# A change to a kernel

A Trainium2 kernel in raw Bass. Each change is traced through the code before it is run; then its result is given, and at the end why.

## The inputs

From the reference program:

~~~python
D_MODEL = 1024
BATCH = 1
SEQ = 1024
DEPTH = 1
CHUNK = 64
QUERY_BLOCK = 128
FOX_HEAD_DIM = 64
N_FOX_HEADS = (D_MODEL // 2) // FOX_HEAD_DIM
D_FOX = N_FOX_HEADS * FOX_HEAD_DIM
GDN_HEAD_DIM = 128
N_GDN_HEADS = (D_MODEL // 2) // GDN_HEAD_DIM
D_GDN = N_GDN_HEADS * GDN_HEAD_DIM
D_MIX = D_FOX + D_GDN
CONV_K = 4
D_FF = 4 * D_MODEL
EPS = 1e-6
PROJ_SIZES = (D_FOX, D_FOX, D_FOX, N_FOX_HEADS, D_GDN, D_GDN, D_GDN, N_GDN_HEADS, N_GDN_HEADS, D_GDN)
D_PROJ = sum(PROJ_SIZES)
kernel_name = "fox_gdn_hymba_sandwich_block"
_drawn_inputs = setup_inputs
def setup_inputs(seed: int = 0) -> dict:
    key = jax.random.key(seed)
    ks = jax.random.split(key, 16)
    f32 = jnp.float32
    def gain(k, n):
        return 1.0 + 0.1 * jax.random.normal(k, (n,), f32)
    x = jax.random.normal(ks[0], (BATCH, SEQ, D_MODEL), f32)
    pre_mix_norm = gain(ks[1], D_MODEL)
    w_in = jax.random.normal(ks[2], (D_MODEL, D_PROJ), f32) * D_MODEL ** -0.5
    fox_f_bias = 3.0 + 0.5 * jax.random.normal(ks[3], (N_FOX_HEADS,), f32)
    fox_out_norm = gain(ks[4], FOX_HEAD_DIM)
    gdn_conv_w = jax.random.normal(ks[5], (CONV_K, 3 * D_GDN), f32) * CONV_K ** -0.5
    gdn_a_log = jnp.log(jax.random.uniform(ks[6], (N_GDN_HEADS,), f32, 1.0, 16.0))
    dt = jnp.exp(jax.random.uniform(ks[7], (N_GDN_HEADS,), f32, np.log(1e-3), np.log(1e-1)))
    gdn_dt_bias = dt + jnp.log(-jnp.expm1(-dt))
    gdn_out_norm = gain(ks[8], GDN_HEAD_DIM)
    w_out = jax.random.normal(ks[9], (D_MIX, D_MODEL), f32) * D_MIX ** -0.5
    post_mix_norm = gain(ks[10], D_MODEL)
    pre_mlp_norm = gain(ks[11], D_MODEL)
    w_up = jax.random.normal(ks[12], (D_MODEL, D_FF), f32) * D_MODEL ** -0.5
    w_down = jax.random.normal(ks[13], (D_FF, D_MODEL), f32) * D_FF ** -0.5
    post_mlp_norm = gain(ks[14], D_MODEL)
    return {"x": x, "pre_mix_norm": pre_mix_norm, "w_in": w_in, "fox_f_bias": fox_f_bias,
            "fox_out_norm": fox_out_norm, "gdn_conv_w": gdn_conv_w, "gdn_a_log": gdn_a_log,
            "gdn_dt_bias": gdn_dt_bias, "gdn_out_norm": gdn_out_norm, "w_out": w_out,
            "post_mix_norm": post_mix_norm, "pre_mlp_norm": pre_mlp_norm, "w_up": w_up,
            "w_down": w_down, "post_mlp_norm": post_mlp_norm}
def setup_inputs(seed=0):
    import zlib
    import numpy as np
    out = dict(_drawn_inputs(seed))
    spreads = {}
    factors = {}
    for name, (base, spread) in spreads.items():
        noise = np.random.default_rng([zlib.crc32(name.encode()), seed]).standard_normal(out[name].shape)
        drawn = base * np.exp(spread * noise) if base else spread * noise
        out[name] = __import__('jax').numpy.asarray(drawn.astype(out[name].dtype))
    for name, factor in factors.items():
        out[name] = (out[name] * factor).astype(out[name].dtype)
    return out
~~~

## The kernel

This version passes the check below. Parts that the changes do not touch are left out, as marked.

~~~python
from contextlib import ExitStack
import itertools
import concourse.bass as bass
from concourse import mybir
F32 = mybir.dt.float32
F32R = mybir.dt.float32r
BF16 = mybir.dt.bfloat16
ALU = mybir.AluOpType
ACT = mybir.ActivationFunctionType
AX_X = mybir.AxisListType.X
P = 128
SEQ = 1024
D = 1024
KT = D // P
NT = SEQ // P
HALF = SEQ // 2
# ... lines 17 to 50 left out
HT = NT // 2
IDENT, DECAY_MASK, LEVEL_MASK = 0, 1, 2
N_CONST = 2 + LEVELS
def numbered(names):
    return {name: n + 1 for n, name in enumerate(names)}
# ... lines 56 to 75 left out
def list_prep(p):
# ... lines 77 to 102 left out
    for part in range(LANE_PARTS):
        to("dve", "lane", p, part)
# ... lines 105 to 227 left out
    before = [reader((p, w, g, l)) for w, l in {
        "X": [("TX", lev - 1)] * (lev > BASE), "TX": [("X", lev), ("XR", lev - 1)],
        "XR": [] if lev < BASE else [("TX", lev)] if lev < LEVELS - 1 else [("X", lev), ("XR", lev - 1)],
        "W": [("XR", LEVELS - 1), ("k", 0)], "U": [("XR", LEVELS - 1), ("v", 0)]}.get(what, [])]
    if what in ("fv", "z", "k", "q", "v"):
        before.append(("sp", "load", what, p))
    elif what in ("N", "A"):
        before += [("sp", "load", w, p) for w in ("k", "q")[:1 if what == "N" else 2]]
    elif (what, lev) in (("X", BASE), ("XR", BASE - 1)):
# ... lines 237 to 246 left out
        before = FOX_CHUNKS[max(FOX_CHUNK[(n, c)] - 1, 0)]
        return [("act", "exp", n)] + [(copied_by(*before), "copy") + before] * ((n, c) != (0, 0))
    if kind == "pv":
        before = [(copied_by(n, c), "copy", n, c), reader((FOX_TILES[n][0], "fv", 1, 0))]
# ... lines 251 to 253 left out
    before = [reader((n, w, c // HT, 0)) for w in "UA"] + [("pool", "qd", n), ("pool", "kd", (n, "k", 1, 0))]
# ... lines 255 to 265 left out
        before = norms_before("gdn", p - 2, 1) if what == "z" else last_state(p - 2) if what == "W" else []
# ... lines 267 to 302 left out
        before = [fill(*n)]
        if what == "v":
            before += [("pool", "power", (p, "k", g, 0))] + [fill(p - 1, "U", g, 0)] * (p >= 1)
        elif what in ("N", "A"):
# ... lines 307 to 317 left out
        before = FOX_TILES[n - 2][2] // 4
# ... lines 319 to 366 left out
    after, way = {key: [] for key in before}, {}
# ... lines 368 to 391 left out
    before = {key: follows(key) for key in keys}
# ... lines 393 to 407 left out
        for engine in ENGINES:
# ... lines 409 to 425 left out
def numbered_of(engine, *kinds):
    return numbered([item for item in ORDER[engine] if item[0] in kinds])
FILLS = [item[1] for item in ORDER["pe"] if item[0] == "fill"]
FILL = numbered(FILLS)
# ... lines 430 to 433 left out
TAIL = numbered(TAILS)
MEAN = numbered([item[1] for item in ORDER["dve"] if item[0] == "tail_mean"])
NORM_SUM = numbered_of("dve", "mean")
K_SCALE = numbered_of("dve", "scale")
FOX_RR = numbered([tail for tail in MEAN if tail[0] == "fox"])
NORMS = [item[1:] for item in ORDER["dve"] if item[0] == "tail_norm"]
NORM = numbered(NORMS)
# ... lines 441 to 445 left out
LATE_OUT = numbered(LATE_SCANS)
# ... lines 447 to 458 left out
IN_SPLIT_ORDER, IN_UP_ORDER = list(IN_BEFORE), list(IN_BEFORE)
# ... lines 460 to 462 left out
IN_UP, IN_SPLIT = numbered(IN_UP_ORDER), numbered(IN_SPLIT_ORDER)
def in_ring_of(f, i):
    if (f, i) in IN_BEFORE:
        return ("A", "X", "B", "A")[IN_BEFORE.index((f, i))]
# ... lines 467 to 482 left out
def in_c(f, what):
    return 5 * f + IN_C_ORDER.index(what) + 1
CONV_OPS = [(side, n, tap) for side in range(2) for n in range(2) for tap in range(1, TAPS)]
CONV_SHARE = ((0, 2), (2, 4), (4, 6), (6, 8), (8, 10), (10, 11), (11, 12))
def conv_count(f, done):
    return len(CONV_OPS) * CONV_PAIRS.index(f) + done
# ... lines 489 to 494 left out
def build(nc, x, pre_mix_norm, w_in, fox_f_bias, fox_out_norm, gdn_conv_w, gdn_a_log,
# ... lines 496 to 502 left out
    with ExitStack() as ctx:
# ... lines 504 to 510 left out
        HK = KT // 2
# ... lines 512 to 639 left out
        def tokens(n):
            return slice(HALO + n * HALF, HALO + (n + 1) * HALF)
# ... lines 642 to 744 left out
        I_S_ORDER = (5, 6, 7, 3)
        I_BT = numbered([(5, 0), (3, 0), (5, 1), (3, 1), (6, 0), (7, 0), (6, 1), (7, 1), (4, 2)])
        BT_PARTS = (slice(0, 3 * P), slice(3 * P, 4 * P), slice(0, 4 * P))
# ... lines 748 to 758 left out
        POST = numbered(POST_ORDER)
        def x_banks(t):
            return banks(6 if t % 2 == 0 else 2, 2)
        def i_bank(f, which):
            return banks(4 * (f % 2) + "abcd".index(which))
        def i_s_count(f, i):
            return 4 * f + I_S_ORDER.index(i) + 1
        def i_weights(f, i):
# ... lines 767 to 773 left out
            return i_s[:, I_S_ORDER.index(i), :, :]
# ... lines 775 to 808 left out
        h_raw = placed("h_raw", 77952, [P, KT, HALF])
        h_b22 = placed("h_b22", 94336, [P, HK, HALF])
        h_t1 = placed("h_t1", 102528, [P, HK, HALF])
# ... lines 812 to 824 left out
        bt_raw = {6: h_raw[:, 0:HK, :], 7: h_t3[:, :, :], 5: h_t1[:, :, :], 4: h_raw[:, HK:KT, :], 3: h_b22[:, :, :]}
# ... lines 826 to 830 left out
        s_w = placed("s_w", 135296, [P, 4, HK, P])
# ... lines 832 to 855 left out
        m_turned = sem("m_turned")
# ... lines 857 to 862 left out
        y_done = sem("y_done")
# ... lines 864 to 867 left out
        h2_raw_ready = sem("h2_raw_ready")
        h2_lo_ready = sem("h2_lo_ready")
        t1_ready = sem("t1_ready")
        t24_ready = sem("t24_ready")
        bt_hi_ready = sem("bt_hi_ready")
        bt_lo_ready = sem("bt_lo_ready")
        s_ready = sem("s_ready")
        u_hi_ready = sem("u_hi_ready")
        u_lo_ready = sem("u_lo_ready")
# ... lines 877 to 896 left out
            return banks(6, 2) if t == 1 else fox_s
        def out_banks(t):
            return banks(2 * (t % 2), 2)
        NPRE = 3
        BEFORE = [(0, 1), (1, 1), (0, 2), (1, 2), (2, 1), (2, 2)]
# ... lines 902 to 908 stand in the diff
        UP, SPLIT = numbered(UP_ORDER), numbered(SPLIT_ORDER)
        def ring_of(f, i):
            if (f, i) in BEFORE:
                return ("A", "X", "B")[BEFORE.index((f, i)) % 3]
            return {1: "A", 2: "B"}.get(i, i)
# ... lines 914 to 918 left out
        def splits_after(f, i):
            if f + 1 == FP:
                return ()
            count, target = SPLIT[(0, 3)], 0
            for g in range(f + 1):
                for j in up_turns(g):
                    count = max(count, target)
# ... lines 926 to 932 stand in the diff
            if f % 2 == 0 and not (first and f == 2):
                return f // 2 + 1
            return {1: 1, 2: 2}[f] if first else (f - 1) // 2 + 3
        def top_slot(f, first=False):
            return 1 if first and f == 2 else f % 2
        C_ORDER = ("u2", "u3", "c22", "c22r", "c21", "c21r", "c12", "c12r")
        def c_count(f, what):
# ... lines 940 to 948 stand in the diff
            if i == 1:
                return top[:, 0:HK, :]
            if i == 2:
                return top[:, HK:KT, :]
            if i == 4:
                return bot[:, HK:KT, :]
            return s_w[:, S_ORDER.index(i), :, :]
        def wait_up_weights(eng, f, i):
# ... lines 957 to 961 left out
            else:
                eng.wait_ge(s_ready, s_count(f, i))
# ... lines 964 to 975 left out
        def wd_wait(eng, quadrant, kf):
            j = [q == quadrant and a <= kf < b for q, a, b in WD_GROUPS].index(True)
# ... lines 978 to 996 left out
        def _(sp):
# ... lines 998 to 1050 left out
            def load_c(kind, h):
# ... lines 1052 to 1057 left out
                dst = c_raw[kind] if h else c_first[kind]
                sp.dma_start(dst[:, :], proj_dram[h, KIND_ROW["G" + kind.upper()], :, :]).then_inc(c_loaded[kind], 16)
# ... lines 1060 to 1139 left out
            def load_lanes(p):
                for g in range(2):
                    sp.wait_ge(dve_prep, DVE_PREP[("read", (p, "N", g, 0))])
                for b in range(NBLOCK):
                    rows = slice(BLOCK * b, BLOCK * (b + 1))
# ... lines 1145 to 1148 left out
            def store_lanes(p):
# ... lines 1150 to 1157 left out
                for b in range(NBLOCK):
                    rows = slice(BLOCK * b, BLOCK * (b + 1))
# ... lines 1160 to 1220 left out
            def load_pair(f):
                sp.wait_ge(s_ready, s_count(f - 2, 3))
# ... lines 1223 to 1225 left out
            def store_act(f, i):
# ... lines 1227 to 1233 left out
                else:
                    tile = s_act[i]
                    sp.wait_ge(act_sums, 4 * f + (7, 5, 6, 3).index(i) + 1)
# ... lines 1237 to 1262 left out
            sp.wait_ge(s_ready, 4 * FP)
# ... lines 1264 to 1270 left out
            for n in range(4, NSTEP):
# ... lines 1272 to 1279 left out
                if n == FP:
                    sp.wait_ge(s_ready, 4 * FP)
# ... lines 1282 to 1296 left out
        def _(act):
            def x_out(t):
                act.wait_ge(x_turned, t + 1)
                turned = x_banks(t).rearrange("p (k m) -> p k m", k=KT)
                if t < HT:
                    cols = slice(t * P, (t + 1) * P)
                    nc.scalar.activation(i_ba_hi[:, :, cols], turned, ACT.Copy).then_inc(x_hi, 1)
                    nc.scalar.activation(i_raw[:, :, cols], turned, ACT.Copy).then_inc(x_raw, 1)
                else:
                    cols = slice((t - HT) * P, (t - HT + 1) * P)
# ... lines 1307 to 1319 left out
            def bt_hi_part(i, part):
                cols = BT_PARTS[part]
                tiles = HT if part else HT - 1
                if i in (6, 4):
                    act.wait_ge(x_t24, 2 * tiles)
                elif i == 5:
                    act.wait_ge(x_t1, tiles)
                elif i == 7:
                    act.wait_ge(x_lo, HT + tiles)
                else:
                    act.wait_ge(x_raw, HT + tiles)
                if i == 7 and part == 0:
                    act.wait_ge(gate_w_lo_ready, 1)
                if i == 3 and part == 0:
                    act.wait_ge(x_normed, NT)
                nc.scalar.activation(i_bt_hi[i][:, :, cols], i_bt_raw[i][:, :, cols], ACT.Copy).then_inc(x_bt_hi, 1)
            def p1_out(f):
                after(act, f, 1)
                if f >= 3:
                    act.wait_ge(i_step, in_c(f - 3, "u2"))
                elif f == 2:
                    act.wait_ge(gate_dve, 4)
                    act.wait_ge(gate_act, 5)
                nc.scalar.activation(i_p1[f % 3][:, :], i_bank(f, "a"), ACT.Copy).then_inc(i_p1_copied, 1)
# ... lines 1344 to 1351 left out
            def c11_out(f):
                after(act, f, 2)
                side_free(f)
                nc.scalar.activation(o_top[f % 2][:, tokens(0)], i_bank(f, "a"), ACT.Copy).then_inc(i_c11_copied, 1)
# ... lines 1356 to 1382 left out
            for t in range(NT):
# ... lines 1384 to 1396 left out
                if t == 6:
                    i_hi(0, 2)
                    p1_out(0)
            x_out(NT - 2)
            i_hi(1, 2)
            p1_out(1)
            bt_hi_part(5, 0)
            bt_hi_part(3, 0)
            x_out(NT - 1)
            bt_hi_part(5, 1)
            bt_hi_part(3, 1)
            for part in range(2):
                for i in (6, 7):
                    bt_hi_part(i, part)
            i_hi(0, 6)
            i_hi(0, 7)
            c11_out(0)
            c11_out(1)
            bt_hi_part(4, 2)
# ... lines 1416 to 1472 left out
            def read(name):
                p, what, g, _ = name
                s, four = p % 2, slice(4 * g, 4 * g + 4)
# ... lines 1476 to 1481 left out
                dst = {"fv": v_tok[s][:, four, :], "z": z_tok[s][:, four, :],
# ... lines 1483 to 1494 left out
                nc.scalar.activation(dst, bank4(FILL[name] - 1), ACT.Copy).then_inc(act_prep, 1)
# ... lines 1496 to 1583 left out
            for f in range(NPAIR):
                for n, i in enumerate(in_turns(f)):
                    if i == 1:
                        p1_out(f)
                    elif i == 2:
                        c11_out(f)
# ... lines 1590 to 1614 left out
            def m_hi_part(t):
                act.wait_ge(m_turned, t + 1)
# ... lines 1617 to 1627 left out
            def h2_out(t):
                act.wait_ge(h2_turned, t + 1)
                if t < HT:
                    cols = slice(t * P, (t + 1) * P)
                    turned = banks(6, 2).rearrange("p (k m) -> p k m", k=KT)
                    nc.scalar.activation(ba_hi[:, :, cols], turned, ACT.Copy).then_inc(h2_hi_ready, 1)
                    nc.scalar.activation(h_raw[:, :, cols], turned, ACT.Copy).then_inc(h2_raw_ready, 1)
                else:
                    cols = slice((t - HT) * P, (t - HT + 1) * P)
                    nc.scalar.activation(h_b22[:, :, cols], banks(7).rearrange("p (k m) -> p k m", k=HK), ACT.Copy).then_inc(h2_raw_ready, 1)
            def up_hi(f, i):
                n, r = (f, i), ring_of(f, i)
                wait_up_weights(act, f, i)
                if RING_BEFORE[n] is not None:
                    act.wait_ge(up_done, UP[RING_BEFORE[n]])
                elif r == "A":
                    act.wait_ge(out_done, NT - 1)
                elif r in ("X", "B"):
                    act.wait_ge(out_done, NT)
                elif r == 6:
                    act.wait_ge(xn_stored[1], 16 * HT)
                    act.wait_ge(h2_normed, NT)
                elif r == 7:
                    act.wait_ge(h2_turned, NT)
                elif r == 5:
                    act.wait_ge(bt_lo_ready, BT[(6, 1)])
                else:
# ... lines 1655 to 1662 stand in the diff
                    act.wait_ge(t1_ready, tiles)
                elif i == 7:
                    act.wait_ge(h2_lo_ready, HT + tiles)
                else:
# ... lines 1667 to 1672 stand in the diff
            def p1_out(f):
                act.wait_ge(up_done, UP[(f, 1)])
                if f >= 3:
                    act.wait_ge(c_step, c_count(f - 3, "u2"))
                elif f == 2:
                    act.wait_ge(xn_stored[0], 16 * HT)
                    act.wait_ge(h2_normed, NT - 1)
                nc.scalar.activation(p1_buf[f % 3][:, :], first_bank(f), ACT.Copy).then_inc(p1_copied, 1)
            def c11_out(f):
                act.wait_ge(up_done, UP[(f, 2)])
                if f >= 3:
                    act.wait_ge(act_sums, 4 * (f - 3) + 3)
                    act.wait_ge(act_stored[(f - 3) % 2], 112 * ((f - 3) // 2 + 1))
                elif f == 0:
                    act.wait_ge(xn_stored[0], 16 * HT)
                else:
                    act.wait_ge(h2_turned, NT - 1)
                nc.scalar.activation(c11[f % 3][:, :], first_bank(f), ACT.Relu).then_inc(c11_relu, 1)
                act.wait_ge(c11_relu, f + 1)
                nc.scalar.activation(c11[f % 3][:, :], c11[f % 3][:, :], ACT.Square).then_inc(c11_ready, 1)
            m_hi_part(0)
            for t in range(NT - 1):
                m_hi_part(t + 1)
                out_square(t)
                if t >= 1:
# ... lines 1698 to 1703 stand in the diff
            up_hi(0, 2)
# ... lines 1705 to 1729 stand in the diff
                    if i == 1:
                        p1_out(f)
                    elif i == 2:
                        c11_out(f)
                    for g, j in splits_after(f, i):
                        up_hi(g, j)
            def d_hi(n):
                s = d_slot(n)
                act.wait_ge(raw_loaded[n % 4], 16 * (GDN_HEADS + n // 4 + 1))
                if n == 0:
                    act.wait_ge(u_lo_ready, SPLIT[(FP - 1, 4)])
                    act.wait_ge(s_ready, 4 * FP)
# ... lines 1742 to 1814 left out
        def _(dve):
            def x_out(t):
                turned = x_banks(t).rearrange("p (k m) -> p k m", k=KT)
                if t < HT:
                    cols = slice(t * P, (t + 1) * P)
                    dve.wait_ge(x_hi, t + 1)
                    dve.wait_ge(x_raw, t + 1)
                    nc.vector.tensor_tensor(i_ba_lo[:, :, cols], turned, i_ba_hi[:, :, cols].bitcast(F32), ALU.subtract).then_inc(x_lo, 1)
                else:
                    cols = slice((t - HT) * P, (t - HT + 1) * P)
                    dve.wait_ge(x_turned, t + 1)
                    nc.vector.tensor_tensor(i_t1[:, :, cols], turned[:, 0:HK, :], i_raw[:, 0:HK, cols], ALU.subtract).then_inc(x_t1, 1)
                    dve.wait_ge(x_raw, t + 1)
                    nc.vector.tensor_tensor(i_t3[:, :, cols], i_b22[:, :, cols], turned[:, 0:HK, :], ALU.subtract).then_inc(x_lo, 1)
            def i_lo(f, i):
                r = in_ring_of(f, i)
                dve.wait_ge(i_hi_ready, IN_SPLIT[(f, i)])
                nc.vector.tensor_tensor(i_ring_lo[r][:, :, :], i_weights(f, i), i_ring_hi[r][:, :, :].bitcast(F32), ALU.subtract).then_inc(i_lo_ready, 1)
            def bt_lo_part(i, part):
                cols = BT_PARTS[part]
                dve.wait_ge(x_bt_hi, I_BT[(i, part)])
                if i == 4:
                    dve.wait_ge(gate_done, 2)
                nc.vector.tensor_tensor(i_bt_lo[i][:, :, cols], i_bt_raw[i][:, :, cols], i_bt_hi[i][:, :, cols].bitcast(F32), ALU.subtract).then_inc(x_bt_lo, 1)
# ... lines 1839 to 1859 left out
            nc.vector.tensor_tensor(gate_w_lo[:, :, :], gate_w[:, :, :], gate_w_hi[:, :, :].bitcast(F32), ALU.subtract).then_inc(gate_w_lo_ready, 1)
            bt_lo_part(5, 0)
            bt_lo_part(3, 0)
            x_out(NT - 1)
            bt_lo_part(5, 1)
            bt_lo_part(3, 1)
            for part in range(2):
                for i in (6, 7):
                    bt_lo_part(i, part)
# ... lines 1869 to 1876 left out
            bt_lo_part(4, 2)
            log_rows = slice(ROW_CUM, ROW_BETA + GDN_HEADS)
            g_rows = slice(ROW_G, ROW_G + GDN_HEADS)
            r_rows = slice(ROW_REST, ROW_REST + GDN_HEADS)
            def gates(n):
                if n == 0:
                    dve.wait_ge(gate_act, 4)
                    dve.wait_ge(gate_read, 2)
                    nc.vector.scalar_tensor_tensor(out=gate_y[log_rows, :], in0=gate_y[log_rows, :], scalar=0.0, in1=gate_u[log_rows, :],
                                                   op0=ALU.min, op1=ALU.subtract, reverse1=True).then_inc(gate_dve, 1)
# ... lines 1887 to 1896 left out
                else:
                    dve.wait_ge(gate_dve, 4)
                    by_chunk = gate_rows[g_rows, :].rearrange("p (n c) -> p n c", c=CHUNK)
                    nc.vector.tensor_tensor(gate_rows[r_rows, :].rearrange("p (n c) -> p n c", c=CHUNK),
                                            by_chunk[:, :, CHUNK - 1:CHUNK].to_broadcast([GDN_HEADS, NCHUNK, CHUNK]), by_chunk,
                                            ALU.subtract).then_inc(gate_dve, 1)
            def gates_out(half):
                dve.wait_ge(gate_turned, 2 + half)
                cols = slice(half * HT, (half + 1) * HT)
                nc.vector.tensor_copy(gates_all[:, BETA, :, cols], turned_gates(ROW_BETA)).then_inc(gates_copied, 1)
                nc.vector.tensor_scalar(gates_all[:, MINUS_G, :, cols], turned_gates(ROW_G), -1.0, None, ALU.mult).then_inc(gates_copied, 1)
            def c_out(f, i):
                after(dve, f, i)
                if i == 6:
                    dve.wait_ge(i_p1_copied, f + 1)
                    if f >= 1:
                        dve.wait_ge(i_step, in_c(f - 1, "c12"))
                    nc.vector.tensor_tensor(i_u2[:, :], i_bank(f, "b"), i_p1[f % 3][:, :], ALU.add).then_inc(i_step, 1)
                    return
                if i == 7:
                    dve.wait_ge(i_step, in_c(f, "u2"))
                    nc.vector.tensor_tensor(i_u3[:, :], i_bank(f, "c"), i_u2[:, :], ALU.add).then_inc(i_step, 1)
                    return
                if i == 5:
                    if f >= 2 and pair_is_conv(f - 2):
                        dve.wait_ge(tap0_done, 2 * CONV_PAIRS.index(f - 2) + 2)
                        dve.wait_ge(conv_step, conv_count(f - 2, len(CONV_OPS)))
                    elif f >= 2:
                        dve.wait_ge(proj_stored[f % 2], stores_of(f - 2))
                    dve.wait_ge(i_step, in_c(f, "u3"))
                    nc.vector.tensor_tensor(o_bot[f % 2][:, tokens(1)], i_bank(f, "d"), i_u3[:, :], ALU.add).then_inc(i_step, 1)
                elif i == 4:
                    nc.vector.tensor_tensor(o_bot[f % 2][:, tokens(0)], i_bank(f, "c"), i_u2[:, :], ALU.add).then_inc(i_step, 1)
                elif i == 3:
                    nc.vector.tensor_tensor(o_top[f % 2][:, tokens(1)], i_bank(f, "d"), i_u2[:, :], ALU.add).then_inc(i_step, 1)
            def conv(f, a, b):
                for op in range(a, b):
                    s, n, tap = CONV_OPS[op]
                    if n == 0 and tap == 1:
                        dve.wait_ge(tap0_done, 2 * CONV_PAIRS.index(f) + s + 1)
                    dst = conv_y[s][:, n * HALF:(n + 1) * HALF]
                    if tap > 1:
                        dve.wait_ge(conv_step, conv_count(f, op))
                    nc.vector.scalar_tensor_tensor(out=dst, in0=side(f, s)[:, n * HALF + tap:(n + 1) * HALF + tap], scalar=conv_tap(f, s, tap),
                                                   in1=dst, op0=ALU.mult, op1=ALU.add).then_inc(conv_step, 1)
            def k_lo(n):
                dve.wait_ge(k_hi_ready, n + 1)
                lower = slice(FOX_DIM, 2 * FOX_DIM)
                nc.vector.tensor_tensor(k_parts(n)[lower, :], kk_raw[lower, :], k_parts(n)[lower, :].bitcast(F32), ALU.subtract).then_inc(k_lo_ready, 1)
# ... lines 1946 to 1958 left out
            def norm_scale(name):
                p, _, g, _ = name
                four = slice(4 * g, 4 * g + 4)
# ... lines 1962 to 1976 left out
            def lane(tile, offset, *dims):
                return bass.AP(tile[:, :].tensor, offset, [[tile.shape[1], LANES]] + [list(d) for d in dims])
            def lanes(p, part):
                done = LANE_OPS * p
                if part == 0:
# ... lines 1982 to 1998 left out
                elif part == 1:
# ... lines 2000 to 2012 left out
                elif part == 2:
# ... lines 2014 to 2024 left out
            def read(name):
                p, what, g, lev = name
                s, four = p % 2, slice(4 * g, 4 * g + 4)
# ... lines 2028 to 2072 left out
            def scan_v_new(h, c):
                dve.wait_ge(scan_v, h * (NCHUNK - 1) + c)
                nc.vector.tensor_tensor(v_new[:, :], u_all[h % 2][:, c, :], scan_ps[:, 0:P], ALU.subtract).then_inc(v_new_ready, 1)
# ... lines 2076 to 2085 left out
            def mean(tail):
                what, n, half = tail
                cols = slice(half * HT, (half + 1) * HT)
# ... lines 2089 to 2141 left out
            c_out(0, 6)
            i_lo(0, 4)
            c_out(0, 7)
            i_lo(0, 3)
            for f in range(NPAIR):
                for n, i in enumerate(in_turns(f)):
                    if i > 2 and (f, i) not in ((0, 6), (0, 7)):
                        c_out(f, i)
# ... lines 2150 to 2168 left out
            def m_lo_part(t):
                dve.wait_ge(m_hi_ready, t + 1)
                nc.vector.tensor_tensor(m_lo[t % 2][:, :, :], mixed_banks(t).rearrange("p (k m) -> p k m", k=KT), m_hi[t % 2][:, :, :].bitcast(F32),
                                        ALU.subtract).then_inc(m_lo_ready, 1)
            def h2_lo_part(t):
                dve.wait_ge(h2_raw_ready, t + 1)
                cols = slice(t * P, (t + 1) * P)
                nc.vector.tensor_tensor(ba_lo[:, :, cols], banks(6, 2).rearrange("p (k m) -> p k m", k=KT), ba_hi[:, :, cols].bitcast(F32),
                                        ALU.subtract).then_inc(h2_lo_ready, 1)
            def t1_part(t):
                cols = slice((t - HT) * P, (t - HT + 1) * P)
                dve.wait_ge(h2_turned, t + 1)
                nc.vector.tensor_tensor(h_t1[:, :, cols], banks(6).rearrange("p (k m) -> p k m", k=HK), h_raw[:, 0:HK, cols],
                                        ALU.subtract).then_inc(t1_ready, 1)
            def t3_part(t):
                cols = slice((t - HT) * P, (t - HT + 1) * P)
                dve.wait_ge(h2_raw_ready, t + 1)
                nc.vector.tensor_tensor(h_t3[:, :, cols], h_b22[:, :, cols], banks(6).rearrange("p (k m) -> p k m", k=HK),
                                        ALU.subtract).then_inc(h2_lo_ready, 1)
# ... lines 2188 to 2191 left out
            def out_norm(t):
# ... lines 2193 to 2195 left out
                nc.vector.scalar_tensor_tensor(out=y_buf[t % 2][:, :], in0=out_banks(t), scalar=o_rs[:, t:t + 1], in1=post_mix_row[:, :],
                                               op0=ALU.mult, op1=ALU.mult).then_inc(y_done, 1)
            def x_new_add(t):
                dve.wait_ge(row_loaded[t % 2], 16 * (GDN_HEADS + t // 2 + 1))
                dve.wait_ge(y_done, t + 1)
                nc.vector.tensor_tensor(x_t[t % 2][:, :], x_t[t % 2][:, :], y_buf[t % 2][:, :], ALU.add).then_inc(x_new_ready, 1)
            def h2_norm(t):
                dve.wait_ge(o_power, 2 * t + 2)
                nc.vector.scalar_tensor_tensor(out=y_buf[t % 2][:, :], in0=x_t[t % 2][:, :], scalar=o_rs[:, NT + t:NT + t + 1], in1=pre_mlp_row[:, :],
                                               op0=ALU.mult, op1=ALU.mult).then_inc(h2_normed, 1)
            def up_lo(f, i):
                r = ring_of(f, i)
# ... lines 2208 to 2214 stand in the diff
            for t in range(NT - 1):
                m_lo_part(t + 1)
                out_mean(t, 0)
                if 1 <= t <= HT:
                    h2_lo_part(t - 1)
                elif t > HT:
                    t1_part(t - 1)
                out_norm(t)
                if t > HT:
                    t3_part(t - 1)
# ... lines 2225 to 2253 stand in the diff
                dve.wait_ge(c_step, c_count(f, what) - 1)
                nc.vector.scalar_tensor_tensor(out=tile[:, :], in0=tile[:, :], scalar=0.0, in1=tile[:, :], op0=ALU.max, op1=ALU.mult).then_inc(c_step, 1)
            def c_out(f, i):
                dve.wait_ge(up_done, UP[(f, i)])
                if i == 6:
                    dve.wait_ge(p1_copied, f + 1)
                    psum_add(f, "u2", "b", p1_buf[f % 3][:, :], u2_buf[:, :])
                elif i == 7:
                    dve.wait_ge(c_step, c_count(f, "u2"))
                    psum_add(f, "u3", "c", u2_buf[:, :], u3_buf[:, :])
                elif i == 5:
# ... lines 2265 to 2270 stand in the diff
                elif i == 4:
                    psum_add(f, "c21", "c", u2_buf[:, :], c21[f % 2][:, :])
                    relu_square(f, "c21r", c21[f % 2])
                elif i == 3:
                    psum_add(f, "c12", "d", u2_buf[:, :], c12[f % 2][:, :])
                    relu_square(f, "c12r", c12[f % 2])
            def d_lo(n):
                s = d_slot(n)
                dve.wait_ge(d_hi_ready, 2 * n + 1)
# ... lines 2280 to 2290 stand in the diff
            def c22_block(m):
                dve.wait_ge(d_done, 5 * FP)
                dve.wait_ge(evac_act, E_BACK + m + 1)
                nc.vector.tensor_tensor(c_bot[:, m, HALF:D], banks(4 + m), c_bot[:, m, 0:HALF], ALU.add).then_inc(evac_dve, 1)
            def c21_block(m):
# ... lines 2296 to 2350 left out
        def _(pool):
# ... lines 2352 to 2361 left out
            def x_t24_part(t):
                cols = slice((t - HT) * P, (t - HT + 1) * P)
                pool.wait_ge(x_t1, t - HT + 1)
                pool.wait_ge(x_raw, t + 1)
                nc.gpsimd.tensor_tensor(i_raw[:, 0:HK, cols], i_b22[:, :, cols], i_t1[:, :, cols], ALU.subtract).then_inc(x_t24, 1)
                pool.wait_ge(x_t24, 2 * (t - HT) + 1)
                nc.gpsimd.tensor_tensor(i_raw[:, HK:KT, cols], i_raw[:, HK:KT, cols], i_raw[:, 0:HK, cols], ALU.subtract).then_inc(x_t24, 1)
            def s_part(f, i):
                top, bot = i_top[f % 2], i_bot[f % 2]
                a11, a12, a21, a22 = top[:, 0:HK, :], top[:, HK:KT, :], bot[:, 0:HK, :], bot[:, HK:KT, :]
                dst = i_s[:, I_S_ORDER.index(i), :, :]
                if f >= 1:
                    pool.wait_ge(i_lo_ready, IN_SPLIT[(f - 1, i)])
                if i == 5:
                    pool.wait_ge(top_loaded[f % 2], 16 * (f // 2 + 1))
                    pool.wait_ge(bot_loaded[f % 2], 16 * (f // 2 + 1))
                    nc.gpsimd.tensor_tensor(dst, a21, a22, ALU.add).then_inc(i_s_ready, 1)
                elif i == 6:
                    pool.wait_ge(i_s_ready, i_s_count(f, 5))
                    nc.gpsimd.tensor_tensor(dst, i_s[:, 0, :, :], a11, ALU.subtract).then_inc(i_s_ready, 1)
                elif i == 7:
                    nc.gpsimd.tensor_tensor(dst, a11, a21, ALU.subtract).then_inc(i_s_ready, 1)
                else:
                    pool.wait_ge(i_s_ready, i_s_count(f, 6))
                    nc.gpsimd.tensor_tensor(dst, a12, i_s[:, 1, :, :], ALU.subtract).then_inc(i_s_ready, 1)
# ... lines 2387 to 2394 left out
            s_part(0, 5)
            s_part(0, 6)
            x_t24_part(NT - 1)
            s_part(0, 7)
            s_part(0, 3)
            for i in I_S_ORDER:
                s_part(1, i)
# ... lines 2402 to 2406 left out
            for f in range(2, NPAIR):
                for i in I_S_ORDER:
                    s_part(f, i)
# ... lines 2410 to 2416 left out
            def k_decayed(name):
                p, _, g, _ = name
                four = slice(4 * g, 4 * g + 4)
# ... lines 2420 to 2434 left out
            def queries(i):
# ... lines 2436 to 2440 left out
                nc.gpsimd.tensor_tensor(q_lo[i % 2][:, :], src, q_hi[i % 2][:, :].bitcast(F32), ALU.subtract).then_inc(q_ready, 1)
            def power(tail):
                what, n, half = tail
                cols = slice(half * HT, (half + 1) * HT)
# ... lines 2445 to 2449 left out
            def w_lo_part(c):
                pool.wait_ge(w_out_hi, c + 1)
                nc.gpsimd.tensor_tensor(big_lo[:, :, c * P:(c + 1) * P], w_out_raw[c % 7][:, :, :], big_hi[:, :, c * P:(c + 1) * P].bitcast(F32),
                                        ALU.subtract).then_inc(w_out_lo, 1)
# ... lines 2454 to 2479 left out
                    w_lo_part(n)
            heads_over(pool)
            nc.gpsimd.memset(halves[:, :], -0.5).then_inc(cleared, 1)
            pool.wait_ge(cleared, 10)
            def power(n):
# ... lines 2485 to 2495 stand in the diff
                top, bot = w_top[f % 2], w_bot[f % 2]
                a11, a12, a21, a22 = top[:, 0:HK, :], top[:, HK:KT, :], bot[:, 0:HK, :], bot[:, HK:KT, :]
# ... lines 2498 to 2515 stand in the diff
                pool.wait_ge(c_step, c_count(f, "c12r"))
                if f >= 1:
                    pool.wait_ge(act_stored[(f - 1) % 2], 112 * ((f - 1) // 2 + 1))
                nc.gpsimd.tensor_tensor(s_act[7][:, :], a11, a21, ALU.subtract).then_inc(act_sums, 1)
                nc.gpsimd.tensor_tensor(s_act[5][:, :], a21, a22, ALU.add).then_inc(act_sums, 1)
                pool.wait_ge(act_sums, 4 * f + 2)
                nc.gpsimd.tensor_tensor(s_act[6][:, :], s_act[5][:, :], a11, ALU.subtract).then_inc(act_sums, 1)
                pool.wait_ge(act_sums, 4 * f + 3)
                nc.gpsimd.tensor_tensor(s_act[3][:, :], a12, s_act[6][:, :], ALU.subtract).then_inc(act_sums, 1)
# ... lines 2525 to 2538 stand in the diff
                if f + 2 < FP:
                    for i in S_ORDER:
                        s_part(f + 2, i)
                act_sum_part(f)
            def t_part(i, kf):
# ... lines 2544 to 2546 left out
                if i == 7:
                    wd_wait(pool, (1, 1), kf)
                    wd_wait(pool, (0, 1), kf)
                    nc.gpsimd.tensor_tensor(b12, b22, b12, ALU.subtract).then_inc(t_ready, 1)
# ... lines 2551 to 2554 left out
                elif i == 4:
                    pool.wait_ge(t_ready, t_count(6, kf))
                    pool.wait_ge(d_lo_ready, 2 * (FP + kf) + 2)
                    nc.gpsimd.tensor_tensor(b21, b21, b11, ALU.subtract).then_inc(t_ready, 1)
                else:
                    pool.wait_ge(d_lo_ready, 2 * (3 * FP + kf) + 2)
                    nc.gpsimd.tensor_tensor(b12, b22, b11, ALU.subtract).then_inc(t_ready, 1)
# ... lines 2562 to 2571 left out
        def _(pe):
# ... lines 2573 to 2627 left out
            def turn_gates(half):
# ... lines 2629 to 2635 left out
                for t in range(HT):
                    cols = slice((half * HT + t) * P, (half * HT + t + 1) * P)
# ... lines 2638 to 2666 left out
            def prep(name):
# ... lines 2668 to 2679 left out
                tok = [slice((4 * g + i) * P, (4 * g + i + 1) * P) for i in range(4)]
# ... lines 2681 to 2703 left out
                elif what == "X":
# ... lines 2705 to 2712 left out
                    else:
                        four_halves(f, slice(HB, P), lambda i: n_low[0:HB, g, i, HB:], lambda i: t_inv[0:HB, g, i, 0:HB])
# ... lines 2715 to 2724 left out
                elif what == "XR":
                    after_act("X", g, lev)
                    after_act("XR", g, lev - 1)
                    four_halves(f, slice(0, HB), lambda i: xb[HB:, g, i, 0:HB], lambda i: r_inv[HB:, g, i, HB:])
# ... lines 2729 to 2849 left out
            def turn_mixed(t):
# ... lines 2851 to 2861 left out
                last.then_inc(m_turned, 1)
# ... lines 2863 to 2870 left out
            for t in range(NT):
# ... lines 2872 to 2874 left out
                if t >= 2:
                    pe.wait_ge(y_done, t - 1)
                for n in range(2):
                    acc = banks(2 * (t % 2) + n)
                    cols = slice(n * HALF, (n + 1) * HALF)
# ... lines 2880 to 2886 left out
            def up(f, i):
# ... lines 2888 to 2898 left out
                if (f, i) == (0, 1):
                    pe.wait_ge(h2_lo_ready, HT)
                    pe.wait_ge(y_done, NT - 1)
# ... lines 2902 to 2909 left out
                elif f == 0:
                    pe.wait_ge(bt_lo_ready, BT[(i, 1)])
                    pe.wait_ge(y_done, NT)
                elif f == 1:
                    if i == 6:
                        pe.wait_ge(c11_relu, NPRE)
# ... lines 2916 to 2924 left out
                if f == 0 and i in (4, 3):
                    pe.wait_ge(bt_lo_ready, BT[(i, 1)])
                for k in range(HK):
                    nc.tensor.matmul(acc, ring_hi[r][:, k, :], b_hi[:, k, :], start=(first and k == 0), stop=False, skip_group_check=True)
                    nc.tensor.matmul(acc, ring_hi[r][:, k, :], b_lo[:, k, :], start=False, stop=False, skip_group_check=True)
# ... lines 2930 to 2936 stand in the diff
                s, acc = d_slot(n), d_bank(n // FP, m)
                cols = slice(m * P, (m + 1) * P)
                nc.tensor.matmul(acc, da_hi[s][:, cols], db_hi[s][:, :], start=start, stop=False, skip_group_check=True)
                nc.tensor.matmul(acc, da_hi[s][:, cols], db_lo[s][:, :], start=False, stop=False, skip_group_check=True)
                return nc.tensor.matmul(acc, da_lo[s][:, cols], db_hi[s][:, :], start=False, stop=stop, skip_group_check=True)
# ... lines 2942 to 2976 left out
def shape_constants():
    import numpy as np
    row, col = np.arange(P)[:, None], np.arange(P)[None, :]
    tiles = np.zeros((N_CONST + 1, P, P), np.float32)
    tiles[IDENT] = row == col
    same_chunk = row // CHUNK == col // CHUNK
    tiles[DECAY_MASK] = np.where(same_chunk & (col >= row), 0.0, -1e30)
    tiles[N_CONST] = np.where(col <= row, 0.0, -1e30)
    for lev in range(LEVELS):
        size = 2 ** lev
        tiles[LEVEL_MASK + lev] = (row // (2 * size) == col // (2 * size)) & (col // size % 2 == 1) & (row // size % 2 == 0)
    keep = np.ones((P, SEQ), np.float32)
    keep[ROW_G:ROW_G + 32, ::CHUNK] = 0.0
    return np.ascontiguousarray(tiles.transpose(1, 0, 2).reshape(P, (N_CONST + 1) * P)), keep
# ... lines 2991 to 3011 left out
~~~

## The check

Each version is built for the chip and then run in the instruction-level simulator with its race detector on. The run must end, and the outputs must be finite and agree with the reference within bounds. A version can fail by a data race, a semaphore race, a deadlock, NaN or inf, wrong values, a read of memory that it has not written, or a refusal by the build. The simulator fills memory that was never written with NaN and refuses most reads of bytes that still belong to an earlier tile.

## Change 1, to the kernel above

~~~diff
--- before.py
+++ after.py
@@ -902,7 +902,7 @@
         UP_ORDER = list(BEFORE)
         SPLIT_ORDER = list(BEFORE)
         def up_turns(f):
-            return (6, 7, 5, 4, 3) if f < NPRE else (1, 6, 7, 5, 2, 4, 3)
+            return (7, 6, 5, 4, 3) if f == 0 else (6, 7, 5, 4, 3) if f < NPRE else (1, 6, 7, 5, 2, 4, 3)
         for f in range(FP):
             SPLIT_ORDER += [(f, i) for i in up_turns(f)]
             UP_ORDER += [(f, i) for i in ((1, 6, 2, 7, 5, 4, 3) if f == FP - 1 else up_turns(f))]
@@ -926,7 +926,7 @@
                     target = SPLIT[(g + 1, j)] if (g + 1, j) not in BEFORE else 0
                     if (g, j) == (f, i):
                         return SPLIT_ORDER[count:max(count, target)]
-        S_ORDER = (5, 6, 7, 3)
+        S_ORDER = (7, 5, 6, 3)
         def s_count(f, i):
             return 4 * f + S_ORDER.index(i) + 1
         def top_count(f, first=False):
@@ -940,9 +940,8 @@
             return 8 * f + C_ORDER.index(what) + 1
         def c_bank(f, which):
             return banks(4 * (f % 2) + "abcd".index(which))
-        BT_ORDER = [(i, part) for part in range(2) for i in (6, 7, 5, 4, 3)]
-        BT = numbered(BT_ORDER)
-        BT_COLS = (slice(0, 3 * P), slice(3 * P, 4 * P))
+        BT_PIECES = {(6, 0): (0, 2), (7, 0): (0, 3), (7, 1): (3, 4), (6, 1): (2, 4), (5, 1): (0, 4), (4, 1): (0, 4), (3, 1): (0, 4)}
+        BT = numbered(list(BT_PIECES))
         def up_weights(f, i):
             first = (f, i) in BEFORE
             top, bot = w_top[top_slot(f, first)], w_bot[f % 2]
@@ -1655,8 +1654,8 @@
                     act.wait_ge(bt_lo_ready, BT[(4, 1)])
                 nc.scalar.activation(ring_hi[r][:, :, :], up_weights(f, i), ACT.Copy).then_inc(u_hi_ready, 1)
             def bt_hi_part(i, part):
-                cols = BT_COLS[part]
-                tiles = HT - 1 + part
+                begin, tiles = BT_PIECES[(i, part)]
+                cols = slice(begin * P, tiles * P)
                 if i in (6, 4):
                     act.wait_ge(t24_ready, 2 * tiles)
                 elif i == 5:
@@ -1667,6 +1666,8 @@
                     act.wait_ge(h2_raw_ready, HT + tiles)
                 if i != 6:
                     act.wait_ge(out_done, NT)
+                elif part == 0:
+                    act.wait_ge(m_turned, NT)
                 nc.scalar.activation(bt_hi[i][:, :, cols], bt_raw[i][:, :, cols], ACT.Copy).then_inc(bt_hi_ready, 1)
             def first_bank(f):
                 return banks((0, 4, 5)[f]) if f < NPRE else c_bank(f, "a")
@@ -1698,6 +1699,7 @@
                     h2_out(t - 1)
                 x_new_square(t)
             up_hi(0, 1)
+            bt_hi_part(6, 0)
             out_square(NT - 1)
             up_hi(1, 1)
             h2_out(NT - 2)
@@ -1705,25 +1707,24 @@
             p1_out(0)
             x_new_square(NT - 1)
             up_hi(1, 2)
-            bt_hi_part(6, 0)
+            bt_hi_part(7, 0)
             p1_out(1)
-            bt_hi_part(7, 0)
-            bt_hi_part(5, 0)
-            c11_out(0)
+            h2_out(NT - 1)
+            up_hi(0, 7)
+            bt_hi_part(7, 1)
             up_hi(2, 1)
             up_hi(2, 2)
-            bt_hi_part(4, 0)
-            h2_out(NT - 1)
-            bt_hi_part(3, 0)
+            bt_hi_part(6, 1)
+            c11_out(0)
+            up_hi(0, 6)
+            p1_out(2)
+            bt_hi_part(5, 1)
             c11_out(1)
-            p1_out(2)
-            for i in (6, 7, 5, 4, 3):
-                bt_hi_part(i, 1)
-            up_hi(0, 6)
-            up_hi(0, 7)
+            up_hi(0, 5)
+            bt_hi_part(4, 1)
+            up_hi(0, 4)
             c11_out(2)
-            up_hi(0, 5)
-            up_hi(0, 4)
+            bt_hi_part(3, 1)
             up_hi(0, 3)
             for f in range(FP):
                 for i in up_turns(f):
@@ -2208,7 +2209,8 @@
                 dve.wait_ge(u_hi_ready, SPLIT[(f, i)])
                 nc.vector.tensor_tensor(ring_lo[r][:, :, :], up_weights(f, i), ring_hi[r][:, :, :].bitcast(F32), ALU.subtract).then_inc(u_lo_ready, 1)
             def bt_lo_part(i, part):
-                cols = BT_COLS[part]
+                begin, end = BT_PIECES[(i, part)]
+                cols = slice(begin * P, end * P)
                 dve.wait_ge(bt_hi_ready, BT[(i, part)])
                 nc.vector.tensor_tensor(bt_lo[i][:, :, cols], bt_raw[i][:, :, cols], bt_hi[i][:, :, cols].bitcast(F32), ALU.subtract).then_inc(bt_lo_ready, 1)
             m_lo_part(0)
@@ -2225,29 +2227,40 @@
                 x_new_add(t)
                 out_mean(t, 1)
                 h2_norm(t)
+            def t24_last():
+                cols = slice((HT - 1) * P, HT * P)
+                dve.wait_ge(t24_ready, 2 * (HT - 1))
+                dve.wait_ge(t1_ready, HT)
+                dve.wait_ge(h2_raw_ready, NT)
+                nc.vector.tensor_tensor(h_raw[:, 0:HK, cols], h_b22[:, :, cols], h_t1[:, :, cols], ALU.subtract).then_inc(t24_ready, 1)
+                dve.wait_ge(t24_ready, 2 * HT - 1)
+                nc.vector.tensor_tensor(h_raw[:, HK:KT, cols], h_raw[:, HK:KT, cols], h_raw[:, 0:HK, cols], ALU.subtract).then_inc(t24_ready, 1)
             up_lo(0, 1)
+            bt_lo_part(6, 0)
             t1_part(NT - 2)
             out_mean(NT - 1, 0)
             up_lo(1, 1)
             out_norm(NT - 1)
             x_new_add(NT - 1)
+            up_lo(0, 2)
             t3_part(NT - 2)
-            up_lo(0, 2)
             out_mean(NT - 1, 1)
             up_lo(1, 2)
             h2_norm(NT - 1)
-            bt_lo_part(6, 0)
             bt_lo_part(7, 0)
-            up_lo(2, 1)
-            up_lo(2, 2)
-            bt_lo_part(5, 0)
             t1_part(NT - 1)
             t3_part(NT - 1)
-            bt_lo_part(4, 0)
-            bt_lo_part(3, 0)
-            for i in (6, 7, 5, 4, 3):
-                bt_lo_part(i, 1)
-                up_lo(0, i)
+            t24_last()
+            up_lo(2, 1)
+            bt_lo_part(7, 1)
+            up_lo(0, 7)
+            up_lo(2, 2)
+            bt_lo_part(6, 1)
+            up_lo(0, 6)
+            bt_lo_part(5, 1)
+            up_lo(0, 5)
+            bt_lo_part(4, 1)
+            up_lo(0, 4)
             def psum_add(f, what, bank, other, dst):
                 nc.vector.tensor_tensor(dst, c_bank(f, bank), other, ALU.add).then_inc(c_step, 1)
             def relu_square(f, what, tile):
@@ -2265,6 +2278,8 @@
                     if f >= 2:
                         dve.wait_ge(act_sums, 4 * (f - 2) + 4)
                         dve.wait_ge(act_stored[f % 2], 112 * (f // 2))
+                    elif f == 0:
+                        dve.wait_ge(bt_lo_ready, BT[(3, 1)])
                     dve.wait_ge(c_step, c_count(f, "u3"))
                     psum_add(f, "c22", "d", u3_buf[:, :], c22[f % 2][:, :])
                     relu_square(f, "c22r", c22[f % 2])
@@ -2280,11 +2295,15 @@
                 nc.vector.tensor_tensor(da_lo[s][:, :], a_raw[n % 4][:, :], da_hi[s][:, :].bitcast(F32), ALU.subtract).then_inc(d_lo_ready, 1)
                 dve.wait_ge(d_hi_ready, 2 * n + 2)
                 nc.vector.tensor_tensor(db_lo[s][:, :], d_moving(n), db_hi[s][:, :].bitcast(F32), ALU.subtract).then_inc(d_lo_ready, 1)
+            c_out(0, 6)
+            c_out(0, 7)
+            bt_lo_part(3, 1)
+            up_lo(0, 3)
             for f in range(FP):
                 for i in up_turns(f):
                     if (f, i) == (FP - 1, 3):
                         d_lo(0)
-                    if i > 2:
+                    if i > 2 and (f, i) not in ((0, 6), (0, 7)):
                         c_out(f, i)
                     for g, j in splits_after(f, i):
                         up_lo(g, j)
@@ -2485,11 +2504,13 @@
                 col = (n // 2 + NT * (n % 2)) if n < 2 * NT else n
                 pool.wait_ge(o_mean, n + 1)
                 nc.gpsimd.tensor_tensor(o_rs[:, col:col + 1], o_ms[:, col:col + 1], halves[:, 0:1], ALU.pow).then_inc(o_power, 1)
-            def t24_part(t):
+            def t2_part(t):
                 cols = slice((t - HT) * P, (t - HT + 1) * P)
                 pool.wait_ge(t1_ready, t - HT + 1)
                 pool.wait_ge(h2_raw_ready, t + 1)
                 nc.gpsimd.tensor_tensor(h_raw[:, 0:HK, cols], h_b22[:, :, cols], h_t1[:, :, cols], ALU.subtract).then_inc(t24_ready, 1)
+            def t4_part(t):
+                cols = slice((t - HT) * P, (t - HT + 1) * P)
                 pool.wait_ge(t24_ready, 2 * (t - HT) + 1)
                 nc.gpsimd.tensor_tensor(h_raw[:, HK:KT, cols], h_raw[:, HK:KT, cols], h_raw[:, 0:HK, cols], ALU.subtract).then_inc(t24_ready, 1)
             def s_part(f, i):
@@ -2498,18 +2519,18 @@
                 dst = s_w[:, S_ORDER.index(i), :, :]
                 if f >= 1:
                     pool.wait_ge(u_lo_ready, SPLIT[(f - 1, i)])
-                if i == 5:
+                if i == 7:
                     pool.wait_ge(top_loaded[f % 2], 16 * (NPAIR // 2 + top_count(f)))
                     pool.wait_ge(bot_loaded[f % 2], 16 * (NPAIR // 2 + f // 2 + 1))
+                    nc.gpsimd.tensor_tensor(dst, a11, a21, ALU.subtract).then_inc(s_ready, 1)
+                elif i == 5:
                     nc.gpsimd.tensor_tensor(dst, a21, a22, ALU.add).then_inc(s_ready, 1)
                 elif i == 6:
                     pool.wait_ge(s_ready, s_count(f, 5))
-                    nc.gpsimd.tensor_tensor(dst, s_w[:, 0, :, :], a11, ALU.subtract).then_inc(s_ready, 1)
-                elif i == 7:
-                    nc.gpsimd.tensor_tensor(dst, a11, a21, ALU.subtract).then_inc(s_ready, 1)
+                    nc.gpsimd.tensor_tensor(dst, s_w[:, S_ORDER.index(5), :, :], a11, ALU.subtract).then_inc(s_ready, 1)
                 else:
                     pool.wait_ge(s_ready, s_count(f, 6))
-                    nc.gpsimd.tensor_tensor(dst, a12, s_w[:, 1, :, :], ALU.subtract).then_inc(s_ready, 1)
+                    nc.gpsimd.tensor_tensor(dst, a12, s_w[:, S_ORDER.index(6), :, :], ALU.subtract).then_inc(s_ready, 1)
             def act_sum_part(f):
                 a11, a12, a21, a22 = c11[f % 3][:, :], c21[f % 2][:, :], c12[f % 2][:, :], c22[f % 2][:, :]
                 pool.wait_ge(c11_ready, f + 1)
@@ -2525,14 +2546,17 @@
             for t in range(NT):
                 power(2 * t)
                 if t > HT:
-                    t24_part(t - 1)
+                    t2_part(t - 1)
+                if HT < t < NT - 1:
+                    t4_part(t - 1)
                 power(2 * t + 1)
+            pool.wait_ge(y_done, NT)
+            s_part(0, 7)
+            t4_part(NT - 2)
+            s_part(0, 5)
             pool.wait_ge(h2_normed, NT)
-            for i in (5, 6):
-                s_part(0, i)
-            t24_part(NT - 1)
-            for i in (7, 3):
-                s_part(0, i)
+            s_part(0, 6)
+            s_part(0, 3)
             for i in S_ORDER:
                 s_part(1, i)
             for f in range(FP):
@@ -2930,7 +2954,7 @@
                     last = nc.tensor.matmul(acc, ring_lo[r][:, k, :], b_hi[:, k, :], start=False, stop=(k == HK - 1), skip_group_check=True)
                 last.then_inc(up_done, 1)
             for n, (f, i) in enumerate(UP_ORDER):
-                if n == 4:
+                if n == 3:
                     turn_h2(NT - 1)
                 up(f, i)
             def d_product(n, m, start, stop):
~~~

### Trace

1. The hunks, in order.
 - `up_turns(0)` becomes (7,6,5,4,3). This feeds `SPLIT_ORDER`, `UP_ORDER`, `SPLIT` and `UP`.
 - `S_ORDER` becomes (7,5,6,3). This sets the slots of `s_w` and the counts on `s_ready`.
 - `BT_PIECES` replaces the two-part column split. There are seven pieces, counted on `bt_hi_ready` and `bt_lo_ready`.
 - ScalarE: `bt_hi_part` takes its range from the piece, piece (6,0) waits on `m_turned`, and the calls of `up_hi`, `bt_hi_part`, `p1_out`, `c11_out` and `h2_out` are reordered.
 - VectorE: `bt_lo_part` follows, `t24_last` is new, and the calls of `up_lo` and `t3_part` are reordered. `c_out(0,6)` and `c_out(0,7)` are pulled ahead, and `c_out(0,5)` gains a wait.
 - GpSimd: `t24_part` is split into `t2_part` and `t4_part`, tile 7 is dropped, and `s_part` is reordered behind `y_done`.
 - TensorE: `turn_h2(NT - 1)` moves from n == 4 to n == 3.

2. `BT_PIECES`. The numbers are (6,0)=1, (7,0)=2, (7,1)=3, (6,1)=4, (5,1)=5, (4,1)=6, (3,1)=7. ScalarE issues 6,0; 7,0; 7,1; 6,1; 5,1; 4,1; 3,1, and VectorE issues the same sequence, so both counters agree. Columns: operand 6 covers tiles 0-2 and 2-4, operand 7 covers 0-3 and 3-4, and 5, 4 and 3 cover 0-4 at once. Nothing is missed. The keys `BT[(6, 1)]`, `BT[(4, 1)]` and `BT[(i, 1)]` all exist. Piece (6,0) waits `t24_ready` for 2*2 = 4, and (6,1) and (4,1) wait for 8.

3. `t24_ready` now has two incrementing engines. Can an early VectorE increment satisfy a GpSimd-counted wait? GpSimd runs t2(4)=1, t4(4)=2, t2(5)=3, t4(5)=4, t2(6)=5, t4(6)=6. `t24_last` begins with `dve.wait_ge(t24_ready, 2 * (HT - 1))`, which is 6, so its two increments are always 7 and 8. The second operation waits for 7. It also waits `t1_ready` for 4 and `h2_raw_ready` for 8. The count is sound. Both operands lie in SBUF and are legal for VectorE.

4. `S_ORDER`. Slots are 7→0, 5→1, 6→2, 3→3, at 2048 bytes each. The sums for 6 and 3 now index `S_ORDER.index(5)` and `S_ORDER.index(6)`. Operand 7 comes first and takes over the load waits. Issue order 7,5,6,3 on GpSimd equals the numbering. `load_pair` waits on `s_count(f - 2, 3)`, still the last. What `s_w` overlays is left out. Slots 0 and 1 now need `y_done` at 8 and slots 2 and 3 need `h2_normed` at 8, which are waits in the printed code; the placement cannot be checked.

5. `SPLIT`. `BEFORE` is unchanged and `SPLIT_ORDER` starts as a copy of it, so (0,1)=1, (1,1)=2, (0,2)=3, (1,2)=4, (2,1)=5, (2,2)=6, and with the new `up_turns(0)` (0,7)=7, (0,6)=8, (0,5)=9, (0,4)=10, (0,3)=11. No printed line alters the list before `UP, SPLIT = numbered(UP_ORDER), numbered(SPLIT_ORDER)`. `up_hi` increments `u_hi_ready` by one per call, so ScalarE must call in this order for the numbers to name the right operands.

6. ScalarE's calls after the change: `up_hi(0, 1)` makes 1, `up_hi(1, 1)` 2, `up_hi(0, 2)` 3, `up_hi(1, 2)` 4. Then come `bt_hi_part(7, 0)`, `p1_out(1)`, `h2_out(NT - 1)` and `up_hi(0, 7)`, which makes **5**. Then `bt_hi_part(7, 1)`, `up_hi(2, 1)` makes 6, `up_hi(2, 2)` makes 7, and `up_hi(0, 6)` makes 8. Value 5 is numbered for (2,1) but is produced by (0,7).

7. Does VectorE still see (2,1) finished? Its `up_lo(2, 1)` does `dve.wait_ge(u_hi_ready, SPLIT[(f, i)])`, that is 5, then reads `ring_hi[r]`. `ring_of(2, 1)` has index 4 in `BEFORE`, 4 % 3 = 1, so ring "X". The wait passes once `up_hi(0, 7)` has written ring 7. ScalarE has not yet run `bt_hi_part(7, 1)` or the copy of (2,1) into `ring_hi["X"]`.

8. Could another wait order them? VectorE's preceding calls are `bt_lo_part(7, 0)` (bt_hi 2), `t1_part(7)`, `t3_part(7)` and `t24_last` (h2_raw 8, t24 6). The h2_raw value comes from `h2_out(NT - 1)`, issued on ScalarE before `up_hi(0, 7)`. The GpSimd counts depend on nothing from `up_hi(2, 1)`. `bt_lo_part(7, 1)`, which follows ScalarE's `bt_hi_part(7, 1)`, comes after `up_lo(2, 1)` on VectorE. In the other direction, `up_hi(2, 1)` waits for its weights and, through `RING_BEFORE`, for an earlier `up_done`; neither waits for this read. So VectorE's read of `ring_hi["X"]` and ScalarE's write to it are unordered. The Trainium skill's architecture overview states that engines run in parallel and are ordered only through semaphores, so nothing closes this.

9. The same swap on the low side. VectorE's increments of `u_lo_ready` are (2,1)=5, `up_lo(0, 7)`=6, `up_lo(2, 2)`=7. The wait of `up` for its weights is in left-out lines; if it uses `SPLIT[(2, 2)]` = 6, TensorE could read `ring_lo["B"]` before it is written. That remains secondary. On the high side `up_lo(0, 7)` waits for 7, reached only after `up_hi(2, 2)`, so `up_lo(2, 2)` itself is ordered.

10. Could a deadlock come before it? `h2_out(NT - 1)` needs `turn_h2` at n == 3, behind up(0,1), up(1,1) and up(0,2). Those need `u_lo_ready` up to 3, and `up_lo(0, 2)` now precedes `t3_part(NT - 2)`. `h2_norm(7)` needs `o_power` 16. GpSimd's last `power` sits behind `t2_part(6)`, which needs `t1_ready` 3 and `h2_raw_ready` 7, both available. `c_out(0, 6)` and `c_out(0, 7)` need up numbers 8 and 7, which need pieces 6 and 7 only; `bt_lo_part(3, 1)` after them is not needed by either. `c_out(0, 5)` waits for 7 on `bt_lo_ready`, which was issued before it. No cycle shows in the printed lines.

11. Weighing. The counters of steps 2 to 4 hold. The increments of `u_hi_ready` all come from ScalarE in order, so this is not a clash of incrementers; the value simply names the wrong operation. The consequence is an unordered SBUF read by VectorE against a write by ScalarE on `ring_hi["X"]`, present on every schedule as a missing order. Stale values for pair 2's first product would be its later effect. The forecast is that the race detector reports it first.

Verdict before the run: it fails with a data race (chance of passing: 4 in 100).

### Result

The version failed with a data race.

~~~text
RaceCondition: Single-core race (core 0)
READ(w_top1_245) without proper synchronization with prior op WRITE(w_top1_245) that updates top_loaded1 to 144, but this READ only waited on top_loaded1 >= 128. The prior op is SDMA packets on HWDGE queue of SP (qSPDynamicHW) engines 0,1,2,3,4,5,6,7,8,9,10,11,12,13,14,15 (#245 on engine 0).
Prior Instruction I-805 :  SP DMACopy wait:S[u_lo_ready]>=4 out=[dt.float32@w_top1_245_set:[[1024, 128], [128, 8], [1, 128]]] in=[dt.float32@in_w_up_dram_set+256:[[4096, 128], [524288, 8], [1, 128]]] queue=qSPDynamicHW mode=Copy oob_is_err=True cce_op=AluOpType.bypass single_packet=False ant_dge_precooked=True  update:S[top_loaded1]+=16
Current Instruction I-6513 : DVE TensorTensor wait:S[u_hi_ready]>=5 out=[dt.float32r@ring_lo_X_258_set:[[512, 128], [1, 512]]] in=[dt.float32@w_top1_245_set:[[1024, 128], [1, 512]], dt.float32@ring_hi_X_250_set:[[512, 128], [1, 512]]] op=AluOpType.subtract  update:S[u_lo_ready]++1
~~~

## Trying a fix

Steps 6, 7 and 9 found it: u_hi_ready>=5 in I-6513 is met by (0, 7), so the read of w_top1 follows no wait for 144 on top_loaded1. Issue order must equal SPLIT on both engines; moving each (0, 7) call leaves UP untouched.

~~~diff
--- before.py
+++ after.py
@@ -1711,8 +1711,8 @@
             p1_out(1)
             h2_out(NT - 1)
-            up_hi(0, 7)
             bt_hi_part(7, 1)
             up_hi(2, 1)
             up_hi(2, 2)
+            up_hi(0, 7)
             bt_hi_part(6, 1)
             c11_out(0)
@@ -2254,6 +2254,6 @@
             up_lo(2, 1)
             bt_lo_part(7, 1)
+            up_lo(2, 2)
             up_lo(0, 7)
-            up_lo(2, 2)
             bt_lo_part(6, 1)
             up_lo(0, 6)
~~~

Both engines now issue (2, 1), (2, 2), (0, 7), (0, 6) as 5, 6, 7, 8, so each wait names its own operand and top_loaded1 is ordered through up_hi(2, 1). The copies of pair 2 need only loads and up_done up to 3, so no cycle appears. The risk that remains is an overlay in left-out lines, hidden by the first race: the early t24_last, the slots of s_w, or u2_buf. Chance of passing: 77 in 100.

The patched version passed the check.

The pass confirms that matching the issue order to `SPLIT` on both engines cures the fault; the patched version was not run on a chip. It gives up the early place of both (0, 7) calls, and the rest of the change stays. The reported read is mended by the first hunk, and the second answers the low-side swap of step 9; neither hunk was tested alone. The try credits the trace with too much: steps 6 and 7 found the early count, but no step names `w_top1`, and the swap of step 9 is on `u_lo_ready`. Nor must the order equal `SPLIT` for this race to go: it is enough that `up_hi(2, 1)` comes no later than its number. That pair 2 needs `up_done` only up to 3 rests on the left-out lines that fill `RING_BEFORE`. No other printed place shows the slip.

## Why change 1 failed

The rule comes from the code: a wait for a number in `SPLIT` covers an operation only while that operation's place in issue order is no later than that number. Before the change `up_hi(2, 1)` was the fifth `up_hi` call, so the wait of `up_lo(2, 1)` covered the ring copy and, through `wait_up_weights`, the load of the weights. The lines of `wait_up_weights` that wait for that load are left out, but the patched version adds no wait of its own for it and passed.

A chip could be harmed too: the engines run in parallel and are ordered only by semaphores, so VectorE could subtract using old or half-loaded weights (not run).

The trace in hindsight. The verdict was right, and steps 6 and 7 decided it.

Step 11 misses in what the race detector reports first: it expected VectorE's read of `ring_hi["X"]` against ScalarE's write, while the message names the read of `w_top1` against a DMA. The race on `ring_hi["X"]` has the same cause but is not named there.

Step 9 rested on left-out lines of `up` for its effect; its low-side swap, 6 against 7, is in the printed code, and the patched version does not have it, because `up_lo(2, 2)` is again sixth. Step 8's use of `RING_BEFORE` in `up_hi` is printed, but the lines that fill it are left out.

To carry over. When calls that increment one counter are reordered, list them in issue order and compare each with the number its waiters use. A place later than the number leaves the waiter uncovered unless another wait covers it, as in step 9 the wait of `up_lo(0, 7)` for 7 did for `up_lo(2, 2)`; an earlier place is still covered, though its waiter then waits for more than it needs, and that has to be checked for a deadlock. Then list every operand of the waiter, including the DMA-loaded source that it reaches only through that count.
